# A change to a kernel

A Trainium2 kernel in raw Bass. Each change is traced through the code before it is run; then its result is given, and at the end why.

## The inputs

From the reference program:

~~~python
D_MODEL = 1024
BATCH = 1
SEQ = 256
DEPTH = 2
N_MIXERS = 2
N_MLA_LAYERS = (DEPTH + 1) // 2
N_SB_LAYERS = DEPTH // 2
BLOCK_Q = 128
EPS = 1e-6
MLA_HEADS = 8
MLA_Q_LORA = 384
MLA_KV_LORA = 256
MLA_NOPE = 128
MLA_ROPE = 64
MLA_V = 128
ROPE_THETA = 10000.0
POS_OFFSET_MAX = 4096
SB_HEADS = 8
SB_HEAD_DIM = D_MODEL // SB_HEADS
MEM_LEN = 256
MEM_HEADS = 4
MEM_HEAD_DIM = 128
D_FF = 4 * D_MODEL
NEG_BIG = -1e30
N_A_LAYERS = DEPTH // 2
N_B_LAYERS = DEPTH - N_A_LAYERS
ALPHA = (2.0 * DEPTH) ** 0.25
BETA = (8.0 * DEPTH) ** -0.25
LN_EPS = 1e-5
NEG_INF = -1e30
RET_HEADS = 4
RET_QK_DIM = D_MODEL // RET_HEADS
RET_V_DIM = 2 * D_MODEL // RET_HEADS
RET_CHUNK = 128
RET_IN = 2 * RET_HEADS * RET_QK_DIM + 2 * RET_HEADS * RET_V_DIM
NSA_HEADS = 16
NSA_GROUPS = 4
NSA_REP = NSA_HEADS // NSA_GROUPS
NSA_HEAD_DIM = D_MODEL // NSA_HEADS
N_BRANCH = 3
CMP_STRIDE = 16
CMP_LEN = 2 * CMP_STRIDE
CMP_HIDDEN = 256
SLC_BLOCK = 64
SLC_TOPK = 16
WINDOW = 512
Q_BLOCK = 128
def setup_inputs(seed=0):
    out = dict(first_inputs(seed))
    for name, value in second_inputs(seed + 1).items():
        if name != "x":
            out[name + "_2"] = value
    return out
def setup_inputs(seed=0):
    import zlib
    import numpy as np
    out = dict(_drawn_inputs(seed))
    spreads = {}
    factors = {'norm_mix': 3.725,
     'norm_cross': 8.0,
     'norm_mem': 7.554,
     'mla_g_q': 8.0,
     'mla_g_kv': 5.909,
     'ada_b_2': 3.32,
     'kv_ada_b_2': 29.213,
     'cmp_pe_2': 8.0,
     'cmp_b1_2': 62.566}
    for name, (base, spread) in spreads.items():
        noise = np.random.default_rng([zlib.crc32(name.encode()), seed]).standard_normal(out[name].shape)
        drawn = base * np.exp(spread * noise) if base else spread * noise
        out[name] = jnp.asarray(drawn.astype(out[name].dtype))
    for name, factor in factors.items():
        out[name] = (out[name] * factor).astype(out[name].dtype)
    return out
~~~

## The kernel

This version passes the check below. Parts that the changes do not touch are left out, as marked.

~~~python
import concourse.bass as bass
import numpy as np
from concourse import mybir
from contextlib import ExitStack
F32 = mybir.dt.float32
F32R = mybir.dt.float32r
I32 = mybir.dt.int32
U32 = mybir.dt.uint32
ALU = mybir.AluOpType
ACT = mybir.ActivationFunctionType
AX_X = mybir.AxisListType.X
P = 128
D = 1024
C = D // P
T = 256
TB = T // P
# ... lines 17 to 20 left out
MLA_H, Q_LORA, KV_LORA, NOPE, ROPE = 8, 384, 256, 128, 64
QC, KVC = Q_LORA // P, KV_LORA // P
SB_H, XA_H, HD = 8, 4, 128
RET_H, RET_DK, RET_DV = 4, 256, 512
NSA_H, NSA_G, NSA_D = 16, 4, 64
CMP_STRIDE, CMP_LEN, CMP_HID = 16, 32, 256
N_CMP = T // CMP_STRIDE - 1
# ... lines 28 to 32 left out
MASKED = -1e30
# ... lines 34 to 37 left out
    (1, 80, "c_2"), (2, 0, "ada_b_2"),
]
# ... lines 40 to 50 stand in the diff
UNITS = first_units()
MODS = DEPTH * 48 + 16
# ... lines 53 to 62 left out
def shape_constants():
    f = np.float32
    part = np.arange(P)
    eye = np.eye(P, dtype=f)
# ... lines 67 to 74 stand in the diff
    cmp_one = cmp_open.astype(f).reshape(P, -1)
    inv_freq = (f(ROPE_THETA) ** (-np.arange(0, ROPE, 2, dtype=f) / f(ROPE))).astype(f)
    inv_col = inv_freq[(part % ROPE) % (ROPE // 2)][:, None]
# ... lines 78 to 80 left out
    half = np.zeros((ROPE, ROPE), f)
# ... lines 82 to 84 left out
    rot = np.zeros((P, P), f)
    rot[:ROPE, :ROPE] = rot[ROPE:, ROPE:] = half
    twice = np.zeros((P, P), f)
    twice[:ROPE] = np.concatenate([np.eye(ROPE, dtype=f)] * 2, axis=1)
    rot_twice = np.zeros((P, P), f)
    rot_twice[:ROPE] = np.concatenate([half] * 2, axis=1)
    first = np.concatenate([strict, rot, twice, rot_twice], axis=1)
# ... lines 92 to 99 left out
        decay.append(np.concatenate([near, far, near], axis=1) * RET_DK ** -0.5)
# ... lines 101 to 106 left out
    def up(self, k=1):
        self.n += k
        return self.n
def build(nc, I, out):
    with ExitStack() as ctx:
        def sb(name, shape, dt=F32):
            return ctx.enter_context(nc.sbuf_tensor(name, shape, dt))
        def sem(name):
            return ctx.enter_context(nc.semaphore(name))
# ... lines 116 to 120 left out
        tile_ring = sb("tile_ring", [P, RING, D])
        w_high = sb("w_high", [P, 2, D], F32R)
        w_low = sb("w_low", [P, 2, D], F32R)
# ... lines 124 to 129 stand in the diff
        mods = sb("mods", [P, MODS + 3 * C])
        shifts = mods[:, MODS:]
        cmp_w2 = sb("cmp_w2", [P, 2, 2, NSA_D])
# ... lines 133 to 139 left out
        small = sb("small", [P, 64])
        arena = sb("arena", [P, P * T])
        ps = ctx.enter_context(nc.psum_tensor("ps", [P, 8, 512], F32))
        at = 0
        def const(n):
            nonlocal at
# ... lines 146 to 152 stand in the diff
        V_MIX, V_CROSS, V_MEM, V_MLP, V_FINAL = 0, 16, 32, 48, 64
# ... lines 154 to 158 left out
        def region(start):
            pos = [start]
            def take(*dims):
                n = int(np.prod(dims))
                ap = arena[:, pos[0]:pos[0] + n]
                pos[0] += n
                assert pos[0] <= P * T
                if len(dims) == 2:
                    ap = ap.rearrange("p (a b) -> p a b", b=dims[1])
                if len(dims) == 3:
                    ap = ap.rearrange("p (a b c) -> p a b c", b=dims[1], c=dims[2])
                return ap
            take.pos = pos
            return take
        mem = region(0)
        prob = mem(3, TB * T)
        fail = mem(2, TB * T)
        cum = mem(TB * T)
        probT = mem(2, 2 * T)
        QK = mem(2 * C, T)
        QT, KT = QK[:, 0:C, :], QK[:, C:2 * C, :]
        VT = mem(TB, D)
        oT = mem(16, T)
        sq = mem(16, T)
# ... lines 183 to 190 stand in the diff
        lat = mem(6, T)
# ... lines 192 to 202 left out
        mem = region(shared_end)
# ... lines 204 to 209 left out
        mem = region(shared_end)
        raw = mem(2, NSA_G, T)
        blk = mem(2, CMP_LEN // 2, NSA_G * N_CMP)
        b1_row = mem(2, CMP_HID)[0:1, :, :]
        hid_rows = mem(2, CMP_HID)[0:NSA_G * N_CMP, :, :]
# ... lines 215 to 220 stand in the diff
        gates = arena[:, :].rearrange("p (i t) -> p i t", t=T)
        mem = region(P * T // 2)
# ... lines 223 to 242 left out
        unit_done = sem("unit_done")
        unit_taken = sem("unit_taken")
        operand_ready = sem("operand_ready")
        dve_step = sem("dve_step")
        act_step = sem("act_step")
# ... lines 248 to 263 left out
        scores_taken = sem("scores_taken")
        exp_asked = sem("exp_asked")
        exp_done = sem("exp_done")
        tail_ready = sem("tail_ready")
        probs_ready = sem("probs_ready")
        probs_turned = sem("probs_turned")
        turned_taken = sem("turned_taken")
        out_done = sem("out_done")
        out_taken = sem("out_taken")
        hidden_ready = sem("hidden_ready")
# ... lines 274 to 279 stand in the diff
        keys_loaded = sem("keys_loaded")
# ... lines 281 to 294 left out
        def turned(b):
            return ps[:, (6, 3)[b % 2], :]
        def bank(u):
            return ps[:, u % BANKS, :]
        def bank2(u, n=T):
            return ps[:, u % BANKS, 0:2 * n].rearrange("p (a t) -> p a t", t=n)
        block = ctx.enter_context(nc.Block())
        @block.sync
        def _(sp):
# ... lines 304 to 306 left out
            freed = [None] * RING
# ... lines 308 to 482 left out
            def issue_q(i, s):
                src = w_in[:, :, 512 * (i // 2):512 * (i // 2) + 512].rearrange("p c (e n) -> p c e n", e=2)
                dst = ring[:, s, :].rearrange("p (c r e d) -> p c r e d", r=2, e=2, d=NSA_D)
                for r in range(2):
                    for e in range(2):
                        col = P * (i % 2) + NSA_D * r
                        sp.dma_start(dst[:, :, r, e, :], src[:, :, e, col:col + NSA_D]).then_inc(loaded[s], 16)
            panels(4, issue_q, by_unit())
            units.up(4)
            def issue_gate(i, s):
                sp.dma_start(ring[:, s, 0:C * 48].rearrange("p (c n) -> p c n", n=48),
                             w_in[:, :, D:D + 48]).then_inc(loaded[s], 16)
            panels(1, issue_gate, by_unit())
            units.up(1)
            w_o = I["nsa_w_o_2"][0].rearrange("(p2 e r d) n -> p2 e d r n", e=2, r=4, d=NSA_D)
            def issue_wo(i, s):
                for e in range(2):
                    sp.dma_start(ring[e * NSA_D:(e + 1) * NSA_D, s, :].rearrange("p (c n) -> p c n", n=D),
# ... lines 501 to 506 left out
            sp.wait_ge(unit_taken, units.n)
# ... lines 508 to 510 left out
        def _(pool):
# ... lines 512 to 525 left out
            for l in range(DEPTH):
# ... lines 527 to 534 left out
                wide = iota.unsqueeze(1).broadcast_to([P, 8, P])
                with pool.Fori(0, T // 16) as j:
                    for b in range(2):
                        pool.wait_ge(unit_done, j * 4 + (u0 + 2 * b - 2))
                        cols = slots[:, 1, bass.ds(j * 16 + b * 8, 8)].unsqueeze(2).broadcast_to([P, 8, P])
                        nc.gpsimd.tensor_tensor(hot_col[:, b, :, :], wide, cols, ALU.subtract).then_inc(col_diff, 1)
        @block.tensor
        def _(pe):
# ... lines 543 to 552 left out
            def open_unit():
                u = units.n
                units.up()
                if u >= BANKS:
                    pe.wait_ge(unit_taken, u - BANKS + 1)
                return u
            def all_taken():
                pe.wait_ge(unit_taken, units.n)
# ... lines 561 to 664 left out
            def open_sums(src):
# ... lines 666 to 676 stand in the diff
                    if i + 1 < n:
                        begin(i + 1)
                    if 1 <= i <= n:
                        b = items.n + i - 1
                        pe.wait_ge(probs_ready, b + 1)
                        turn(i - 1, prob[:, b % 3, :], turned(b)).then_inc(probs_turned, 1)
                    if i >= 2:
                        k, b = i - 2, items.n + i - 2
                        pe.wait_ge(turned_taken, b + 1)
                        o = outs.n + k // group
                        if k % group == 0 and o >= 1:
                            pe.wait_ge(out_taken, o)
                        mm = weigh(k, probT[:, b % 2, :], ps[:, 7, :])
                        if k % group == group - 1:
                            mm.then_inc(out_done, 1)
                items.up(n)
# ... lines 693 to 701 stand in the diff
                        mm = nc.tensor.transpose(dst[:, kb * T + b * P:kb * T + (b + 1) * P],
                                                 p[:, b * T + kb * P:b * T + (kb + 1) * P], ident)
                return mm
# ... lines 705 to 711 stand in the diff
            pe.wait_ge(rows_loaded, 16 * (len(VECTOR_ROWS) + 5))
            u = open_unit()
            for a in range(3):
                nc.tensor.transpose(bank(u)[:, a * P:(a + 1) * P], vec_rows[:, a, :], ident)
            nc.tensor.transpose(bank(u)[:, 384:384 + 2 * CMP_LEN], pe_rows[:, :],
                                ident[0:2 * CMP_LEN, 0:2 * CMP_LEN]).then_inc(unit_done, 1)
# ... lines 718 to 776 left out
            nc.tensor.matmul(bank(u)[:, T:2 * T], rot_twice[0:ROPE, :], kpe[0:ROPE, :], start=True, stop=True).then_inc(unit_done, 1)
            for i in range(4):
                u = open_unit()
                nc.tensor.matmul(bank(u)[:, 0:T], rot, qpe[:, i, :], start=True, stop=True).then_inc(unit_done, 1)
            wait_operand()
# ... lines 782 to 793 stand in the diff
            def cross_and_mlp(l):
# ... lines 795 to 800 left out
                def scores(h, dst):
# ... lines 802 to 805 left out
                def weigh(h, pT, dst):
# ... lines 807 to 823 left out
            wait_operand()
# ... lines 825 to 835 stand in the diff
            norms = Count()
# ... lines 837 to 849 left out
            def peer(l):
# ... lines 851 to 872 left out
                def turn(k, j):
# ... lines 874 to 1004 left out
            for i in range(4):
# ... lines 1006 to 1011 left out
                                              start=c == 0, stop=c == C - 1)
# ... lines 1013 to 1051 stand in the diff
            layer_norm()
            wait_operand()
# ... lines 1054 to 1060 left out
        def _(act):
            stats, items, steps, relus = Count(), Count(), Count(), Count()
            split, pairs, row_highs, opens = Count(), Count(), Count(), Count()
            A = nc.scalar.activation
            def deviation(widths, eps):
                act.wait_ge(stats_done, stats.up())
# ... lines 1067 to 1100 stand in the diff
                    act.wait_ge(unit_done, j * BANKS + (u0 + q + 1))
                    if begun or q >= 2:
                        act.wait_ge(hidden_ready, j * BANKS + (r0 + q - 1))
                    A(relu[:, q % 2, :], ps[:, (u0 + q) % BANKS, :], ACT.Relu).then_inc(unit_taken, 1)
# ... lines 1105 to 1135 left out
            def high_rows(src, count, rows0):
                n0, r0 = split.n, row_highs.n
# ... lines 1138 to 1158 left out
            A(c_wide, c_wide, ACT.Silu).then_inc(c_ready, 1)
            act.wait_ge(trig_asked, 1)
            A(cosT, trig[:, 0, :], ACT.Sin)
            A(sinT, trig[:, 1, :], ACT.Sin).then_inc(trig_ready, 1)
# ... lines 1163 to 1169 stand in the diff
            deviation([D], eps_rms)
            act.wait_ge(unit_done, UNITS["sb"] + 4)
            high_columns(8, UNITS["sb"] + 4)
            for i in range(SB_H + 1):
# ... lines 1174 to 1186 stand in the diff
            deviation([D], eps_rms)
            norms = Count()
            def layer_norm(m=None, high=False):
                n = norms.up() - 1
                for b in range(C // 2):
                    act.wait_ge(centered, n * C // 2 + b + 1)
                    pair = slice(2 * b, 2 * b + 2)
                    A(sq[:, pair, :], hT[:, pair, :], ACT.Square).then_inc(squared, 1)
# ... lines 1195 to 1253 left out
            act.wait_ge(unit_done, UNITS["retention"] + 8)
            high_columns(16, UNITS["retention"] + 8)
            act.wait_ge(unit_taken, UNITS["groups"])
            A(gT, gT, ACT.Silu).then_inc(silu_ready, 1)
# ... lines 1258 to 1262 left out
            layer_norm(M_KV)
            for c in range(2):
                act.wait_ge(panel_used, ROWS["compression"] + 2 * (c + 1))
# ... lines 1266 to 1272 stand in the diff
            layer_norm()
        @block.vector
        def _(v):
            units, steps, means, items, outs = (Count() for _ in range(5))
# ... lines 1277 to 1280 left out
            def settle(k=1):
                v.wait_ge(dve_step, steps.up(k))
            def take(count, op, n=1):
                if count >= 2 * BANKS and count % BANKS == 0:
                    u0 = units.n
                    with v.Fori(0, count // BANKS) as j:
                        for k in range(BANKS):
                            v.wait_ge(unit_done, j * BANKS + (u0 + k + 1))
                            op(j * BANKS + k, u0 + k).then_inc(unit_taken, 1)
                    units.up(count)
                else:
                    for i in range(count):
                        v.wait_ge(unit_done, units.up())
                        op(i, units.n - 1).then_inc(unit_taken, 1)
            def copy_pair(dst):
                return lambda i, u: V.tensor_copy(dst[:, bass.ds(i * 2, 2), :], bank2(u))
# ... lines 1297 to 1356 left out
            def rms_apply(dst, src, col, chunks=C):
                v.wait_ge(std_ready, stds.up())
                V.reciprocal(rstd[:, 0:T], std[:, 0:T]).then_inc(dve_step, 1)
# ... lines 1360 to 1364 left out
            def residual(panels):
                v.wait_ge(panel_used, bare.up(panels))
                for b in range(4):
                    pair = hT[:, 2 * b:2 * b + 2, :]
# ... lines 1369 to 1408 stand in the diff
            def attend(n, group, pre, post, out, lift=None):
                for i in range(n + 3):
                    if i >= 3 and (i - 3) % group == group - 1:
                        lift_out(out(i - 3))
                    if i < n:
                        pre(i)
                    if 1 <= i <= n:
                        post(i - 1)
# ... lines 1417 to 1425 stand in the diff
            V.tensor_copy(vecs[:, :], ps[:, 0, 0:384]).then_inc(unit_taken, 1)
            take(4, copy_pair(hT))
# ... lines 1428 to 1432 left out
            V.tensor_scalar(pos_f, pos_f, inv_col, None, ALU.mult).then_inc(dve_step, 1)
            settle()
            turns, wide = pe_tmp[:, 0:T], float(1.5 * 2 ** 23)
            V.tensor_scalar(turns, pos_f, float(1.0 / (2 * np.pi)), None, ALU.mult).then_inc(dve_step, 1)
            settle()
            V.tensor_scalar(turns, turns, wide, None, ALU.add).then_inc(dve_step, 1)
# ... lines 1439 to 1460 left out
            V.tensor_copy(lat[:, 4, :], ps[:, (units.n - 1) % BANKS, 0:T]).then_inc(unit_taken, 1)
            v.wait_ge(unit_taken, units.n)
            operand(V.tensor_tensor(sq[:, 0:5, :], lat[:, 0:5, :], lat[:, 0:5, :], ALU.mult))
            v.wait_ge(std_ready, stds.up())
            V.reciprocal(rstd[:, :], std[:, :]).then_inc(dve_step, 1)
            settle()
            for c in range(QC + KVC):
                a = c >= QC
                ins = V.scalar_tensor_tensor(lat[:, c, :], lat[:, c, :], vecs[:, V_GQ + c:V_GQ + c + 1],
                                             rstd[:, a * T:(a + 1) * T], ALU.mult, ALU.mult)
# ... lines 1471 to 1478 stand in the diff
                    h = 4 * i + 2 * pair
                    take(1, lambda _, u: V.tensor_copy(KT[:, h:h + 2, :], bank2(u)))
# ... lines 1481 to 1483 left out
            for i in range(5):
                v.wait_ge(unit_done, units.up())
                z = bank(units.n - 1)
                if i == 0:
                    V.tensor_tensor(kpe, z[:, 0:T], cosT, ALU.mult).then_inc(dve_step, 1)
                    V.tensor_tensor(pe_tmp[:, 0:T], z[:, T:2 * T], sinT, ALU.mult).then_inc(unit_taken, 1)
                    dst = kpe
                else:
                    dst = qpe[:, i - 1, :]
                    V.tensor_tensor(dst, dst, cosT, ALU.mult).then_inc(dve_step, 1)
                    V.tensor_tensor(pe_tmp[:, 0:T], z[:, 0:T], sinT, ALU.mult).then_inc(unit_taken, 1)
                settle()
                v.wait_ge(unit_taken, units.n)
                ins = V.tensor_tensor(dst, dst, pe_tmp[:, 0:T], ALU.add)
                if i < 4:
# ... lines 1499 to 1505 stand in the diff
                m0 = made.n
                each = a * RING
                def beside(k, j):
                    for i in range(a):
# ... lines 1510 to 1512 left out
                        V.scalar_tensor_tensor(z, z, 1.0, c_wide, ALU.mult, ALU.mult,
                                               accum_out=mods[:, bass.ds(m, 1)]).then_inc(mod_used, 1)
                return beside
            def modulations():
                v.wait_ge(mod_used, MODS)
                V.tensor_tensor(mods[:, 0:M_KV], mods[:, 0:M_KV], vecs[:, V_ADAB:V_ADAB + M_KV], ALU.add).then_inc(dve_step, 1)
# ... lines 1519 to 1533 left out
            def cross_and_mlp(l):
                square(hT[:, :, :])
# ... lines 1536 to 1543 stand in the diff
                settle()
# ... lines 1545 to 1565 left out
            take(4, copy_tokens(VT))
            operand(rms_apply(mn, memT, V_MEM + 8))
# ... lines 1568 to 1591 stand in the diff
            cross_and_mlp(1)
# ... lines 1593 to 1600 left out
            def layer_norm(g, n, panels, high=False):
                V.tensor_scalar(hT[:, :, :], hT[:, :, :], ALPHA, None, ALU.mult).then_inc(dve_step, 1)
# ... lines 1603 to 1614 left out
                for b in range(C // 2):
                    pair = hT[:, 2 * b:2 * b + 2, :]
# ... lines 1617 to 1768 left out
            for h in range(RET_H):
                own = oT[:, 4 * h:4 * h + 4, :]
# ... lines 1771 to 1794 left out
            for c in range(2):
                for g in range(NSA_G):
                    for odd in range(2):
                        half = slice(odd * NSA_D, (odd + 1) * NSA_D)
                        mine = g // 2 * 2 + (g % 2 ^ odd)
                        for part in range(2):
                            at = part * CMP_STRIDE
                            src = raw[half, c, mine, at:at + N_CMP * CMP_STRIDE].rearrange("p (n l e) -> p e l n", e=2, l=CMP_STRIDE // 2)
                            pe_term = peT[half, c, at:at + CMP_STRIDE].rearrange("p (l e) -> p e l", e=2)[:, odd, :]
                            ins = V.tensor_tensor(
                                blk[half, c, at // 2:at // 2 + CMP_STRIDE // 2, g * N_CMP:(g + 1) * N_CMP], src[:, odd, :, :],
                                pe_term.unsqueeze(2).broadcast_to([NSA_D, CMP_STRIDE // 2, N_CMP]), ALU.add)
            operand(ins)
# ... lines 1808 to 1832 stand in the diff
            operand(layer_norm(48 + 40, 3, P))
            for b in range(TB):
# ... lines 1835 to 1840 left out
def kernel(**inputs):
# ... lines 1842 to 1845 left out
    turned = [inputs["ada_w_2"][0].T, inputs["ada_w_2"][1].T, inputs["kv_ada_w_2"].T]
# ... lines 1847 to 1854 left out
~~~

## The check

Each version is built for the chip and then run in the instruction-level simulator with its race detector on. The run must end, and the outputs must be finite and agree with the reference within bounds. A version can fail by a data race, a semaphore race, a deadlock, NaN or inf, wrong values, a read of memory that it has not written, or a refusal by the build. The simulator fills memory that was never written with NaN and refuses most reads of bytes that still belong to an earlier tile.

## Change 1, to the kernel above

~~~diff
--- before.py
+++ after.py
@@ -40,11 +40,13 @@
 RING = 4
 PANEL = 2048
 BANKS = 4
+CAUSAL_SPANS = ((0, P), (P, 3 * P))
+FULL_SPANS = ((0, T), (T, 2 * T))
 def first_units():
     start, n = {}, 0
     for name, count in (("setup", 9), ("mla", 24), ("cross0", 6), ("mlp0", 16), ("sb", 12),
                         ("cross1", 6), ("mlp1", 16), ("retention", 24), ("groups", 12), ("route0", 22),
-                        ("weigh0", T // 4), ("shared", 11), ("nsa", 5), ("route1", 22), ("weigh1", T // 4)):
+                        ("weigh0", T // 4), ("shared", 11), ("nsa", 9), ("route1", 22), ("weigh1", T // 4)):
         start[name] = n
         n += count
     return start
@@ -67,8 +69,9 @@
     iota = np.broadcast_to(np.arange(P, dtype=f), (P, P))
     q = part[:, None, None] + P * np.arange(TB)[None, :, None]
     k = np.arange(T)[None, None, :]
-    causal = np.where(q >= k, 0.0, MASKED).astype(f).reshape(P, TB * T)
+    causal = np.where(q >= k, 0.0, MASKED).astype(f).reshape(P, TB * T)[:, 0:P]
     strict = np.where(q > k, 0.0, MASKED).astype(f).reshape(P, TB * T)
+    strict = np.concatenate([strict[:, 0:P], strict[:, T:2 * T]], axis=1)
     end = np.arange(N_CMP)[None, None, :] * CMP_STRIDE + CMP_LEN - 1
     cmp_open = (end <= q)
     cmp_bias = np.where(cmp_open, 0.0, MASKED).astype(f).reshape(P, -1)
@@ -124,6 +127,8 @@
         x_high = sb("x_high", [P, C, T], F32R)
         x_low = sb("x_low", [P, C, T], F32R)
         keep = sb("keep", [P, I["keep_const"].shape[1]])
+        ident_r = sb("ident_r", [P, P], F32R)
+        causal_r = sb("causal_r", [P, P], F32R)
         vecs = sb("vecs", [P, 3 * P])
         pe_rows = sb("pe_rows", [2 * CMP_LEN, 2 * NSA_D])
         peT = sb("peT", [P, 2, CMP_LEN])
@@ -146,7 +151,7 @@
             at += n
             return keep[:, at - n:at]
         ident, iota, ones, zeros = const(P), const(P), const(P), const(P)
-        causal = const(TB * T)
+        causal = const(P)
         cmp_bias, cmp_one = const(TB * N_CMP), const(TB * N_CMP)
         inv_col = const(1)
         eps_rms, eps_ln = const(1), const(1)
@@ -183,8 +188,8 @@
         shared_end = mem.pos[0]
         memT = mem(C, T)
         mn = mem(C, T)
-        first = mem(TB * T + 3 * P)
-        strict, rot, twice, rot_twice = first[:, 0:512], first[:, 512:640], first[:, 640:768], first[:, 768:896]
+        first = mem(6 * P)
+        strict, rot, twice, rot_twice = first[:, 0:3 * P], first[:, 3 * P:4 * P], first[:, 4 * P:5 * P], first[:, 5 * P:6 * P]
         pos_f, cosT, sinT, trig = mem(T), mem(T), mem(T), mem(2, T)
         qpe, kpe = mem(4, T), mem(T)
         pe_tmp = mem(2 * T)
@@ -215,6 +220,9 @@
         cmp_hid = mem(2, 2, NSA_G * N_CMP)
         kT_cmp = mem(NSA_G * N_CMP)
         v_cmp = mem(NSA_G, NSA_D)
+        pick = mem(TB, NSA_H, 32)
+        pickT = mem(NSA_G, T)
+        pick_top, pick_sum = mem(TB, NSA_H), mem(TB, NSA_H)
         kT_slc, kT_win = mem(2, T), mem(2, T)
         v_slc, v_win = mem(TB, NSA_G * NSA_D), mem(TB, NSA_G * NSA_D)
         gate = mem(TB, NSA_H * 3)
@@ -274,6 +282,11 @@
         silu_ready = sem("silu_ready")
         b1_loaded = sem("b1_loaded")
         cmp_ready = sem("cmp_ready")
+        mask_ready = sem("mask_ready")
+        pick_cleared = sem("pick_cleared")
+        pick_scored = sem("pick_scored")
+        pick_raised = sem("pick_raised")
+        pick_weighed = sem("pick_weighed")
         u_turned = sem("u_turned")
         tile_loaded = [sem(f"tile_loaded{s}") for s in range(RING)]
         tile_used = sem("tile_used")
@@ -666,11 +679,16 @@
                 for b in range(4, 8):
                     mm = nc.tensor.matmul(ps[:, b, :], zeros, src[:, 0:2, :], start=True, stop=True, skip_group_check=True)
                 mm.then_inc(sums_open, 1)
-            def attend(n, group, scores, turn, weigh):
+            def masked(mm, dst):
+                for lo in (0, 2 * P):
+                    mm = nc.tensor.matmul(dst[:, lo:lo + P], ident_r[:, :], causal_r[:, :], start=False, stop=True,
+                                          skip_group_check=True)
+                return mm
+            def attend(n, group, scores, turn, weigh, freed=(exp_done, 0)):
                 def begin(i):
                     a = items.n + i
-                    if a >= 2:
-                        pe.wait_ge(scores_taken, a - 1)
+                    if a - 1 > freed[1]:
+                        pe.wait_ge(freed[0], a - 1 - freed[1])
                     scores(i, ps[:, 4 + a % 2, :]).then_inc(scores_done, 1)
                 begin(0)
                 for i in range(n + 2):
@@ -693,9 +711,9 @@
                 outs.up(n // group)
                 pe.wait_ge(out_taken, outs.n)
             def turn_causal(k, p, dst):
-                nc.tensor.transpose(dst[:, 0:P], p[:, 0:P], ident)
-                nc.tensor.transpose(dst[:, P:T], p[:, T:T + P], ident)
-                return nc.tensor.transpose(dst[:, T + P:2 * T], p[:, T + P:2 * T], ident)
+                for lo in (0, P, 2 * P):
+                    mm = nc.tensor.transpose(dst[:, lo:lo + P], p[:, lo:lo + P], ident)
+                return mm
             def turn_full(k, p, dst):
                 for kb in range(2):
                     for b in range(TB):
@@ -705,7 +723,7 @@
             def weigh_causal(v):
                 def body(k, pT, dst):
                     nc.tensor.matmul(dst[:, 0:T], v(k, 0), pT[:, 0:T], start=True, stop=True)
-                    return nc.tensor.matmul(dst[:, P:T], v(k, 1), pT[:, T + P:2 * T], start=False, stop=True,
+                    return nc.tensor.matmul(dst[:, P:T], v(k, 1), pT[:, T:T + P], start=False, stop=True,
                                             skip_group_check=True)
                 return body
             pe.wait_ge(const_loaded, 32)
@@ -782,12 +800,14 @@
             wait_operand()
             def mla_scores(h, dst):
                 half = slice(ROPE * (h % 2), ROPE * (h % 2) + ROPE)
-                for b in range(TB):
+                for b, (lo, hi) in enumerate(CAUSAL_SPANS):
                     blk_q = slice(b * P, (b + 1) * P)
-                    nc.tensor.matmul(dst[:, b * T:(b + 1) * T], QT[:, h, blk_q], KT[:, h, :], start=True, stop=False)
-                    mm = nc.tensor.matmul(dst[:, b * T:(b + 1) * T], qpe[half, h // 2, blk_q], kpe[half, :],
-                                          start=False, stop=True)
-                return mm
+                    nc.tensor.matmul(dst[:, lo:hi], QT[:, h, blk_q], KT[:, h, 0:hi - lo], start=True, stop=False,
+                                     skip_group_check=True)
+                    mm = nc.tensor.matmul(dst[:, lo:hi], qpe[half, h // 2, blk_q], kpe[half, 0:hi - lo],
+                                          start=False, stop=True, skip_group_check=True)
+                return masked(mm, dst)
+            pe.wait_ge(mask_ready, 2)
             attend(MLA_H, 1, mla_scores, turn_causal,
                    weigh_causal(lambda h, kb: VT[:, kb, h * HD:(h + 1) * HD]))
             out_rows(4, oT)
@@ -825,11 +845,12 @@
             split_columns(8)
             all_taken()
             def sb_scores(h, dst):
-                for b in range(TB):
-                    mm = nc.tensor.matmul(dst[:, b * T:(b + 1) * T], QT[:, h, b * P:(b + 1) * P], KT[:, h, :],
+                for b, (lo, hi) in enumerate(CAUSAL_SPANS):
+                    mm = nc.tensor.matmul(dst[:, lo:hi], QT[:, h, b * P:(b + 1) * P], KT[:, h, 0:hi - lo],
                                           start=True, stop=True)
                 return mm
-            attend(SB_H, 1, sb_scores, turn_causal, weigh_causal(lambda h, kb: VT[:, kb, h * HD:(h + 1) * HD]))
+            attend(SB_H, 1, sb_scores, turn_causal, weigh_causal(lambda h, kb: VT[:, kb, h * HD:(h + 1) * HD]),
+                   freed=(scores_taken, items.n))
             split_rows(oT, C)
             cross_and_mlp(1)
             squares([range(C)])
@@ -1013,39 +1034,55 @@
                 mm.then_inc(unit_done, 1)
             stream(1, token_major(xn, 48))
             all_taken()
-            def nsa_item(i):
-                pair, e, kind = i // 6, (i // 3) % 2, i % 3
-                group = 2 * (pair // 4) + e
-                return pair, e, kind, group, slice(e * NSA_D, (e + 1) * NSA_D)
+            def place(head):
+                group = head // 4
+                pair, e = 4 * (group // 2) + head % 4, group % 2
+                return pair, group, slice(e * NSA_D, (e + 1) * NSA_D)
+            for e in range(2):
+                u = open_unit()
+                for b in range(TB):
+                    for k in range(8):
+                        pair, g, half = place(8 * (k // 4) + 4 * e + k % 4)
+                        at = (b * 8 + k) * N_CMP
+                        mm = nc.tensor.matmul(bank(u)[:, at:at + N_CMP], QT[half, pair, b * P:(b + 1) * P],
+                                              kT_cmp[half, g * N_CMP:(g + 1) * N_CMP], start=True, stop=True)
+                mm.then_inc(unit_done, 1)
+            pe.wait_ge(pick_cleared, 1)
+            pe.wait_ge(pick_weighed, 1)
+            for i in range(2):
+                u = open_unit()
+                for gh in range(2):
+                    for b in range(TB):
+                        at, h0 = gh * T + b * P, 8 * i + 4 * gh
+                        mm = nc.tensor.transpose(bank(u)[:, at:at + P],
+                                                 pick[:, b, h0:h0 + 4, :].rearrange("p h n -> p (h n)"), ident)
+                mm.then_inc(unit_done, 1)
+            all_taken()
+            def nsa_head(i):
+                pair, e = i // 4, (i // 2) % 2
+                return 8 * (pair // 4) + 4 * e + pair % 4
             def nsa_scores(i, dst):
-                pair, e, kind, g, half = nsa_item(i)
-                for b in range(TB):
-                    if kind == 2:
-                        keys = kT_cmp[half, g * N_CMP:(g + 1) * N_CMP]
-                        o = dst[:, b * N_CMP:(b + 1) * N_CMP]
-                    else:
-                        keys = (kT_slc, kT_win)[kind][half, g // 2, :]
-                        o = dst[:, b * T:(b + 1) * T]
-                    mm = nc.tensor.matmul(o, QT[half, pair, b * P:(b + 1) * P], keys, start=True, stop=True)
+                pair, g, half = place(nsa_head(i))
+                keys = (kT_slc, kT_win)[i % 2][half, g // 2, :]
+                for b, (lo, hi) in enumerate(CAUSAL_SPANS):
+                    mm = nc.tensor.matmul(dst[:, lo:hi], QT[half, pair, b * P:(b + 1) * P], keys[:, 0:hi - lo],
+                                          start=True, stop=True, skip_group_check=True)
+                return masked(mm, dst)
+            def nsa_weigh(i, pT, dst):
+                head = nsa_head(i)
+                pair, g, half = place(head)
+                v = (v_slc, v_win)[i % 2]
+                cols = slice(g * NSA_D, (g + 1) * NSA_D)
+                nc.tensor.matmul(dst[half, 0:T], v[:, 0, cols], pT[:, 0:T], start=i % 2 == 0, stop=True,
+                                 skip_group_check=True)
+                mm = nc.tensor.matmul(dst[half, P:T], v[:, 1, cols], pT[:, T:T + P], start=False, stop=True,
+                                      skip_group_check=True)
+                if i % 2 == 1:
+                    r0 = 32 * (head % 4)
+                    mm = nc.tensor.matmul(dst[half, 0:T], v_cmp[r0:r0 + N_CMP, g, :], pickT[r0:r0 + N_CMP, 2 * (g % 2) + g // 2, :],
+                                          start=False, stop=True, skip_group_check=True)
                 return mm
-            def nsa_turn(i, p, dst):
-                if i % 3 != 2:
-                    return turn_causal(i, p, dst)
-                for b in range(TB):
-                    mm = nc.tensor.transpose(dst[0:N_CMP, b * P:(b + 1) * P], p[:, b * N_CMP:(b + 1) * N_CMP], ident)
-                return mm
-            def nsa_weigh(i, pT, dst):
-                pair, e, kind, g, half = nsa_item(i)
-                if kind == 2:
-                    return nc.tensor.matmul(dst[half, 0:T], v_cmp[0:N_CMP, g, :], pT[0:N_CMP, 0:T],
-                                            start=False, stop=True, skip_group_check=True)
-                v = (v_slc, v_win)[kind]
-                cols = slice(g * NSA_D, (g + 1) * NSA_D)
-                nc.tensor.matmul(dst[half, 0:T], v[:, 0, cols], pT[:, 0:T], start=kind == 0, stop=True,
-                                 skip_group_check=True)
-                return nc.tensor.matmul(dst[half, P:T], v[:, 1, cols], pT[:, T + P:2 * T], start=False, stop=True,
-                                        skip_group_check=True)
-            attend(3 * NSA_H, 6, nsa_scores, nsa_turn, nsa_weigh)
+            attend(2 * NSA_H, 4, nsa_scores, turn_causal, nsa_weigh)
             out_rows(4, oT, 2)
             layer_norm()
             peer(1)
@@ -1067,34 +1104,25 @@
                 for a, n in enumerate(widths):
                     ins = A(std[:, a * T:(a + 1) * T], ps[:, 7, a * T:(a + 1) * T], ACT.Sqrt, bias=eps, scale=1.0 / n)
                 ins.then_inc(std_ready, 1)
-            def exponentials(n, width, causal_only):
-                a0 = items.n
+            def exponentials(n, spans):
+                a0, width = items.n, spans[-1][1]
                 for i in range(n + 2):
                     if i >= 2:
-                        a, w = a0 + i - 2, width(i - 2)
+                        a = a0 + i - 2
                         act.wait_ge(probs_turned, a + 1)
-                        dst, src = probT[:, a % 2, :], turned(a)
-                        if w != T:
-                            ins = A(dst[0:w, 0:T], src[0:w, 0:T], ACT.Copy)
-                        elif causal_only:
-                            A(dst[:, 0:T], src[:, 0:T], ACT.Copy)
-                            ins = A(dst[:, T + P:2 * T], src[:, T + P:2 * T], ACT.Copy)
-                        else:
-                            ins = A(dst, src, ACT.Copy)
-                        ins.then_inc(turned_taken, 1)
+                        A(probT[:, a % 2, 0:width], turned(a)[:, 0:width], ACT.Copy).then_inc(turned_taken, 1)
                     if i < n:
                         a = a0 + i
                         act.wait_ge(exp_asked, a + 1)
-                        w = width(i)
-                        for b in range(TB):
-                            p = prob[:, a % 3, b * w:(b + 1) * w]
-                            ins = A(p, p, ACT.Exp, bias=small[:, 4 * (a % 2) + b:4 * (a % 2) + b + 1],
+                        for b, (lo, hi) in enumerate(spans):
+                            ins = A(prob[:, a % 3, lo:hi], ps[:, 4 + a % 2, lo:hi], ACT.Exp,
+                                    bias=small[:, 4 * (a % 2) + b:4 * (a % 2) + b + 1],
                                     accum_out=small[:, 4 * (a % 2) + 2 + b:4 * (a % 2) + 3 + b])
                         ins.then_inc(exp_done, 1)
                 items.up(n)
             def cross_and_mlp(l, u0, rows0):
                 deviation([D], eps_rms)
-                exponentials(XA_H, lambda i: T, False)
+                exponentials(XA_H, FULL_SPANS)
                 deviation([D], eps_rms)
                 r0 = relus.n
                 def relu_of(q, j, begun):
@@ -1163,7 +1191,9 @@
             deviation([D], eps_rms)
             deviation([Q_LORA, KV_LORA], eps_rms)
             deviation([D], eps_rms)
-            exponentials(MLA_H, lambda i: T, True)
+            A(ident_r[:, :], ident, ACT.Copy).then_inc(mask_ready, 1)
+            A(causal_r[:, :], causal, ACT.Copy).then_inc(mask_ready, 1)
+            exponentials(MLA_H, CAUSAL_SPANS)
             opens.up()
             cross_and_mlp(0, UNITS["mlp0"], ROWS["mlp0"])
             deviation([D], eps_rms)
@@ -1174,13 +1204,14 @@
                 if i < SB_H:
                     a = items.n + i
                     act.wait_ge(exp_asked, a + 1)
-                    A(fail[:, a % 2, :], fail[:, a % 2, :], ACT.Exp).then_inc(act_step, 1)
+                    f = fail[:, a % 2, 0:3 * P]
+                    A(f, f, ACT.Exp).then_inc(act_step, 1)
                     act.wait_ge(act_step, steps.up())
-                    A(fail[:, a % 2, :], fail[:, a % 2, :], ACT.Ln, bias=1.0).then_inc(exp_done, 1)
+                    A(f, f, ACT.Ln, bias=1.0).then_inc(exp_done, 1)
                 if i >= 1:
                     a = items.n + i - 1
                     act.wait_ge(tail_ready, i)
-                    A(prob[:, a % 3, :], prob[:, a % 3, :], ACT.Exp).then_inc(probs_ready, 1)
+                    A(prob[:, a % 3, 0:3 * P], prob[:, a % 3, 0:3 * P], ACT.Exp).then_inc(probs_ready, 1)
             items.up(SB_H)
             high_rows(oT, C, ROWS["sb"])
             cross_and_mlp(1, UNITS["mlp1"], ROWS["mlp1"])
@@ -1266,7 +1297,9 @@
                 A(hid_rows[:, c, :], ps[0:NSA_G * N_CMP, 4 + c, 0:CMP_HID], ACT.Gelu_apprx_tanh).then_inc(cmp_ready, 1)
             act.wait_ge(unit_taken, UNITS["route1"])
             A(gate, gate, ACT.Sigmoid).then_inc(silu_ready, 1)
-            exponentials(3 * NSA_H, lambda i: N_CMP if i % 3 == 2 else T, True)
+            act.wait_ge(pick_scored, 1)
+            A(pick[:, :, :, 0:N_CMP], pick[:, :, :, 0:N_CMP], ACT.Exp).then_inc(pick_raised, 1)
+            exponentials(2 * NSA_H, CAUSAL_SPANS)
             opens.up()
             layer_norm(48 + 24, high=True)
             peer(1)
@@ -1369,40 +1402,31 @@
                     ins = V.tensor_tensor(pair, ps[:, 4 + b, :].rearrange("p (a t) -> p a t", t=T), pair, ALU.add)
                 ins.then_inc(dve_step, 1)
                 settle()
-            def soft_pre(i, scale, bias, w=T):
+            def soft_pre(i, spans):
                 a = items.n + i
-                p = prob[:, a % 3, 0:TB * w]
                 v.wait_ge(scores_done, a + 1)
-                src = ps[:, 4 + a % 2, 0:TB * w]
-                if bias is None:
-                    V.tensor_scalar(p, src, scale, None, ALU.mult).then_inc(scores_taken, 1)
-                else:
-                    V.scalar_tensor_tensor(p, src, scale, bias, ALU.mult, ALU.add).then_inc(scores_taken, 1)
-                v.wait_ge(scores_taken, a + 1)
-                top = small[:, 16 + 2 * (a % 2):18 + 2 * (a % 2)]
-                V.tensor_reduce(top, p.rearrange("p (b k) -> p b k", k=w), AX_X, ALU.max).then_inc(dve_step, 1)
-                settle()
-                V.tensor_scalar(small[:, 4 * (a % 2):4 * (a % 2) + 2], top, -1.0, None, ALU.mult).then_inc(exp_asked, 1)
-            def soft_post(i, w=T, gates_of=None, one=None):
+                for b, (lo, hi) in enumerate(spans):
+                    at = 4 * (a % 2) + b
+                    ins = V.tensor_reduce(small[:, at:at + 1], ps[:, 4 + a % 2, lo:hi], AX_X, ALU.max, negate=True)
+                ins.then_inc(exp_asked, 1)
+            def soft_post(i, spans, gates_of=None):
                 b = items.n + i
-                p = prob[:, b % 3, 0:TB * w].rearrange("p (b k) -> p b k", k=w)
                 v.wait_ge(exp_done, b + 1)
                 total = small[:, 4 * (b % 2) + 2:4 * (b % 2) + 4]
                 inv = small[:, 20 + 2 * (b % 2):22 + 2 * (b % 2)]
-                if one is not None:
-                    V.tensor_tensor(p, p, one.rearrange("p (b k) -> p b k", k=w), ALU.mult)
                 V.reciprocal(inv, total).then_inc(dve_step, 1)
                 settle()
-                if gates_of is not None:
-                    V.tensor_tensor(inv, inv, gates_of, ALU.mult).then_inc(dve_step, 1)
-                    settle()
-                V.tensor_tensor(p, p, inv.unsqueeze(2).broadcast_to([P, TB, w]), ALU.mult).then_inc(probs_ready, 1)
+                for a, (lo, hi) in enumerate(spans):
+                    p = prob[:, b % 3, lo:hi]
+                    if gates_of is None:
+                        ins = V.tensor_scalar(p, p, inv[:, a:a + 1], None, ALU.mult)
+                    else:
+                        ins = V.tensor_scalar(p, p, inv[:, a:a + 1], gates_of(a), ALU.mult, ALU.mult)
+                ins.then_inc(probs_ready, 1)
             def lift_turned(i):
                 b = items.n + i
                 v.wait_ge(probs_turned, b + 1)
-                dst, src = probT[:, b % 2, :], turned(b)
-                V.tensor_copy(dst[:, 0:T], src[:, 0:T])
-                V.tensor_copy(dst[:, T + P:2 * T], src[:, T + P:2 * T]).then_inc(turned_taken, 1)
+                V.tensor_copy(probT[:, b % 2, 0:3 * P], turned(b)[:, 0:3 * P]).then_inc(turned_taken, 1)
             def lift_out(dst):
                 v.wait_ge(out_done, outs.up())
                 V.tensor_copy(dst, ps[:, 7, 0:T]).then_inc(out_taken, 1)
@@ -1417,9 +1441,11 @@
                     if lift and 2 <= i < n + 2:
                         lift(i - 2)
                 items.up(n)
-            def softmax_heads(n, scale, bias):
-                attend(n, 1, lambda i: soft_pre(i, scale, bias), soft_post,
+            def softmax_heads(n, spans):
+                attend(n, 1, lambda i: soft_pre(i, spans), lambda i: soft_post(i, spans),
                        lambda i: oT[:, i, :])
+            def scaled_pair(dst, scale):
+                return lambda i, u: V.tensor_scalar(dst[:, bass.ds(i * 2, 2), :], bank2(u), scale, None, ALU.mult)
             v.wait_ge(unit_done, units.up())
             V.tensor_copy(peT[:, :, :],
                           ps[:, 0, 384:384 + 2 * CMP_LEN].rearrange("p (c l) -> p c l", l=CMP_LEN))
@@ -1471,8 +1497,9 @@
             operand(ins)
             square(memT, C)
             for i in range(4):
-                take(1, lambda _, u: V.tensor_copy(QT[:, 2 * i:2 * i + 2, :], bank2(u)))
-                take(1, lambda _, u: V.tensor_copy(qpe[:, i, :], bank(u)[:, 0:T]))
+                scale = float((NOPE + ROPE) ** -0.5)
+                take(1, lambda _, u: V.tensor_scalar(QT[:, 2 * i:2 * i + 2, :], bank2(u), scale, None, ALU.mult))
+                take(1, lambda _, u: V.tensor_scalar(qpe[:, i, :], bank(u)[:, 0:T], scale, None, ALU.mult))
             operand(rms_apply(mn, memT, V_MEM))
             for i in range(2):
                 for pair in range(2):
@@ -1499,7 +1526,7 @@
                     ins.then_inc(dve_step, 1)
                     settle()
             operand(ins)
-            softmax_heads(MLA_H, float((NOPE + ROPE) ** -0.5), causal)
+            softmax_heads(MLA_H, CAUSAL_SPANS)
             residual(4)
             made = Count()
             def modulation(a):
@@ -1536,8 +1563,8 @@
                 take(2, copy_pair(KT))
                 operand(rms_apply(xn, hT, V_CROSS + 8 * l))
                 take(2, copy_tokens(VT))
-                take(2, copy_pair(QT))
-                softmax_heads(XA_H, float(HD ** -0.5), None)
+                take(2, scaled_pair(QT, float(HD ** -0.5)))
+                softmax_heads(XA_H, FULL_SPANS)
                 residual(2)
                 square(hT[:, :, :])
                 rms_apply(whole_x, hT, V_MLP + 8 * l).then_inc(dve_step, 1)
@@ -1568,24 +1595,24 @@
             low_columns(8, lambda i, u: V.tensor_copy(QK[:, bass.ds(i * 2, 2), :], bank2(u)))
             def sb_pre(i):
                 a = items.n + i
-                p = prob[:, a % 3, :]
+                p = prob[:, a % 3, 0:3 * P]
                 v.wait_ge(scores_done, a + 1)
-                V.scalar_tensor_tensor(p, ps[:, 4 + a % 2, :], float(HD ** -0.5), strict,
+                V.scalar_tensor_tensor(p, ps[:, 4 + a % 2, 0:3 * P], float(HD ** -0.5), strict,
                                        ALU.mult, ALU.add).then_inc(scores_taken, 1)
-                v.wait_ge(scores_taken, a + 1)
-                V.scalar_tensor_tensor(fail[:, a % 2, :], p, -1.0, p, ALU.mult, ALU.min).then_inc(exp_asked, 1)
+                v.wait_ge(scores_taken, i + 1)
+                V.scalar_tensor_tensor(fail[:, a % 2, 0:3 * P], p, -1.0, p, ALU.mult, ALU.min).then_inc(exp_asked, 1)
             def sb_post(i):
                 a = items.n + i
-                p, f = prob[:, a % 3, :], fail[:, a % 2, :]
+                p, f = prob[:, a % 3, 0:3 * P], fail[:, a % 2, 0:3 * P]
                 v.wait_ge(exp_done, a + 1)
                 V.scalar_tensor_tensor(f, p, 0.0, f, ALU.max, ALU.add).then_inc(dve_step, 1)
                 settle()
-                for b in range(TB):
-                    ins = V.tensor_tensor_scan(cum[:, b * T:(b + 1) * T][:, ::-1], ones[:, 0:1].broadcast_to([P, T]),
-                                               f[:, b * T:(b + 1) * T][:, ::-1], 0.0, ALU.mult, ALU.subtract)
+                for lo, hi in CAUSAL_SPANS:
+                    ins = V.tensor_tensor_scan(cum[:, lo:hi][:, ::-1], ones[:, 0:1].broadcast_to([P, hi - lo]),
+                                               f[:, lo:hi][:, ::-1], 0.0, ALU.mult, ALU.subtract)
                 ins.then_inc(dve_step, 1)
                 settle()
-                V.tensor_tensor(p, p, cum, ALU.add).then_inc(tail_ready, 1)
+                V.tensor_tensor(p, p, cum[:, 0:3 * P], ALU.add).then_inc(tail_ready, 1)
             attend(SB_H, 1, sb_pre, sb_post, lambda i: oT[:, i, :], lift_turned)
             low_rows(oT, C)
             residual(C)
@@ -1808,25 +1835,50 @@
             bare.up(4)
             take(1, lambda i, u: V.tensor_copy(cmp_hid, bank(u)[:, 0:4 * NSA_G * N_CMP].rearrange("p (c f n) -> p c f n", c=2, f=2)))
             take(1, lambda i, u: V.tensor_copy(kT_cmp, bank(u)[:, 0:NSA_G * N_CMP]))
-            take(1, lambda i, u: V.tensor_copy(v_cmp[0:N_CMP, :, :],
-                                               ps[0:N_CMP, u % BANKS, 0:NSA_G * NSA_D].rearrange("p (g d) -> p g d", d=NSA_D)))
+            def lift_values(i, u):
+                src = ps[0:N_CMP, u % BANKS, 0:NSA_G * NSA_D].rearrange("p (g d) -> p g d", d=NSA_D)
+                for r0 in range(0, P, 32):
+                    ins = V.tensor_copy(v_cmp[r0:r0 + N_CMP, :, :], src)
+                return ins
+            take(1, lift_values)
+            V.memset(pick, 0.0).then_inc(pick_cleared, 1)
+            v.wait_ge(pick_cleared, 1)
             operand(modulate(48))
-            take(4, copy_pair(QT))
+            take(4, scaled_pair(QT, float(NSA_D ** -0.5)))
             take(1, lambda i, u: V.tensor_copy(gate, bank2(u, 48)))
+            wide = [P, TB, NSA_H, N_CMP]
+            slot = pick[:, :, :, 0:N_CMP]
+            open_to = cmp_bias.rearrange("p (b n) -> p b n", n=N_CMP).unsqueeze(2).broadcast_to([P, TB, 8, N_CMP])
+            take(2, lambda i, u: V.tensor_tensor(
+                slot[:, :, 8 * i:8 * i + 8, :],
+                bank(u)[:, 0:TB * 8 * N_CMP].rearrange("p (b h n) -> p b h n", b=TB, n=N_CMP), open_to, ALU.add))
+            v.wait_ge(unit_taken, units.n)
+            V.tensor_reduce(pick_top, slot, AX_X, ALU.max).then_inc(dve_step, 1)
+            settle()
+            V.tensor_tensor(slot, slot, pick_top.unsqueeze(3).broadcast_to(wide), ALU.subtract).then_inc(pick_scored, 1)
+            v.wait_ge(pick_raised, 1)
+            V.tensor_reduce(pick_sum, slot, AX_X, ALU.add).then_inc(dve_step, 1)
+            settle()
+            V.reciprocal(pick_sum, pick_sum).then_inc(dve_step, 1)
             v.wait_ge(silu_ready, silus.up())
-            scale = float(NSA_D ** -0.5)
-            def nsa_pre(i):
-                if i % 3 == 2:
-                    soft_pre(i, scale, cmp_bias, N_CMP)
-                else:
-                    soft_pre(i, scale, causal)
+            settle()
+            by_half = gate.rearrange("p b (g e r k) -> p b e g r k", e=2, r=4, k=3)
+            for e in range(2):
+                own = pick_sum[:, :, 8 * e:8 * e + 8].rearrange("p b (g r) -> p b g r", r=4)
+                ins = V.tensor_tensor(own, own, by_half[:, :, e, :, :, 0], ALU.mult)
+            ins.then_inc(dve_step, 1)
+            settle()
+            open_rows = cmp_one.rearrange("p (b n) -> p b n", n=N_CMP)[:, :, 0:1].broadcast_to([P, TB, NSA_H])
+            V.tensor_tensor(pick_sum, pick_sum, open_rows, ALU.mult).then_inc(dve_step, 1)
+            settle()
+            V.tensor_tensor(slot, slot, pick_sum.unsqueeze(3).broadcast_to(wide), ALU.mult).then_inc(pick_weighed, 1)
+            take(2, copy_pair(pickT))
             def nsa_post(k):
-                pair, e, kind = k // 6, (k // 3) % 2, k % 3
+                pair, e = k // 4, (k // 2) % 2
                 head = 8 * (pair // 4) + 4 * e + pair % 4
-                branch = (1, 2, 0)[kind]
-                small_kind = kind == 2
-                soft_post(k, N_CMP if small_kind else T, gate[:, :, 3 * head + branch], cmp_one if small_kind else None)
-            attend(3 * NSA_H, 6, nsa_pre, nsa_post, lambda k: oT[:, k // 6, :])
+                at = 3 * head + 1 + k % 2
+                soft_post(k, CAUSAL_SPANS, lambda b: gate[:, b, at:at + 1])
+            attend(2 * NSA_H, 4, lambda i: soft_pre(i, CAUSAL_SPANS), nsa_post, lambda k: oT[:, k // 4, :])
             layer_norm(48 + 16, 2, 4, high=True).then_inc(dve_step, 1)
             settle()
             peer(1)
~~~

### Trace

1. The hunks in order.
- Constants: `CAUSAL_SPANS`, `FULL_SPANS`; the "nsa" unit count goes 5 to 9; causal shrinks to 128 columns, strict to 384.
- Buffers: `ident_r`, `causal_r` (F32R), `pick`, `pickT`, `pick_top`, `pick_sum`; semaphores `mask_ready`, `pick_cleared`, `pick_scored`, `pick_raised`, `pick_weighed`.
- PE: `masked`, `attend` with `freed`, packed three-block score layouts in banks 4/5 and 6/3, new compressed branch in four units.
- ACT: exponentials read PSUM directly and write `prob`; mask copies; SB on 384 columns; one Exp on `pick`.
- DVE: negated max from PSUM, scaling moved into Q, `lift_values` in four copies, the compressed softmax, 32 attend items in groups of 4.

2. Constant layout. `strict` is 128 + 256 = 384 columns, and `first` is 384 + 3·128 = 768 = `mem(6 * P)`. The slices 0:384, 384:512, 512:640, 640:768 fit. `causal` keeps columns 0:128, the diagonal block of query block 0, and `const(P)` takes the same width. The host concatenation of `keep_const` is left out.

3. Can scores for item a overwrite bank 4+a%2 too early? `begin` waits `exp_done >= a-1` when a ≥ 2. For a=0 and 1 there is no wait; for a=2 it waits 1, the exponential of item 0, the last reader of bank 4. The DVE max read comes before `exp_asked`, hence before that exponential. In SB, `freed=(scores_taken, items.n)` with items.n = 8+4 = 12: i=0,1 no wait, i=2 waits 1, i=7 waits 6. DVE now waits `scores_taken, i + 1`, and only `sb_pre` increments it in the printed code. SB still raises `exp_done` eight times, so cross1 starts at a=20 with 20 already counted. The counts agree.

4. Who protects `prob[:, a % 3]`, now first written by ACT? At trip i ACT waits `probs_turned, a0+i-1`, so item a-2's transpose, and item a-3's before it, have completed. For `small`: the pre of a+2 follows the post of a, which waited `exp_done`. For `probT`: `turn(a)` follows `weigh(a-2)` on PE, whose matmuls complete in order, so the ACT copy of item a is safe.

5. `mask_ready`: ACT adds 1 twice after its third deviation, and PE waits 2 before the MLA attend. PE has already issued the sums that feed those deviations, as the old `exponentials` call at the same place also needed. No cycle appears here.

6. Does `masked` accumulate? In `mla_scores`, b=0 writes dst[:, 0:128] with `start=True`, then adds the rope term. b=1 then writes dst[:, 128:384] with `start=True`. The Trainium skill's page on PSUM states that a first matmul clears the written bits of the whole 2 KiB bank in the quadrants it writes. All four quadrants are written, so bits of columns 0:128 become clear. The `start=False` mask matmul on 0:128 therefore overwrites the scores with the mask; on 256:384 the bits are set and it adds. Block 0 in MLA would attend uniformly over its open keys. The values remain finite (the row maximum is 0), so this is a wrong-value fault that shows only when outputs are compared. `nsa_scores` repeats it.

7. The compressed branch, indices. Slot 8e+k holds head 8(k//4)+4e+k%4, so slot block 2e+k//4 equals 2(g%2)+g//2, the index `nsa_weigh` uses in `pickT`. The transposed row is 32·(head%4)+n, matching `r0`; `lift_values` fills v_cmp at 0, 32, 64, 96, legal row-tile starts. In `by_half` the gate order (g, r) matches slot 8e+4g+r. The memset fills pad columns, so the transposes read no unwritten data. DVE operands have at most three free dimensions and one PSUM input. These close.

8. The compressed branch, waits. Let N = UNITS["nsa"]. PE opens units N..N+3 (Q), N+4 (gate), N+5 and N+6 (pick scores), then
`pe.wait_ge(pick_weighed, 1)`, then N+7 and N+8 (transposes). So the nine units match the new count and UNITS["route1"] = N+9.
The ACT side is:
`act.wait_ge(unit_taken, UNITS["route1"])`
`A(gate, gate, ACT.Sigmoid).then_inc(silu_ready, 1)`
`act.wait_ge(pick_scored, 1)`
`A(pick...Exp).then_inc(pick_raised, 1)`
The first line is an unchanged context line. Before, it meant N+5, "the gate has been lifted". It now means N+9.

9. Can `unit_taken` reach N+9 while ACT stands there? DVE takes four Q units (N+4), the gate (N+5) and two pick-score units (N+7). It then subtracts the maximum, raises `pick_scored`, and stops at `v.wait_ge(pick_raised, 1)`. Only ACT raises `pick_raised`, after its wait for N+9. The remaining two increments come from `take(2, copy_pair(pickT))`, which stands after `pick_raised`, after `silu_ready` and after `pick_weighed` in DVE's program, and needs the PE transposes. PE stands at `pick_weighed`, which DVE raises only past `pick_raised`.
So ACT needs N+9 with the value at N+7; DVE needs ACT; PE needs DVE. No engine in the cycle can move.

10. Could the absolute count differ, so that N+9 is met early? The old threshold had to cover the gate's lift for the sigmoid to be ordered after DVE's copy into `gate`, so the old value was no lower than the count at the gate. The new one is four higher, and only two units are taken after the gate before DVE blocks. The constant therefore stays unreachable by at least two. PE's `open_unit` waits do not help: unit N+7 is never opened.

11. Remaining places. The sync program still counts `units.up(4)` and `units.up(1)` for this section, with no added 4; the uses after that are partly left out, so nothing is concluded. The arena sum is not formed here, and `region` asserts it.

12. Forecast. Two faults stand. The bank-wide clear in step 6 spoils values in MLA, but it is finite and would be noticed only at the comparison. The wait cycle in steps 8 to 10 holds on every schedule and stops the run in the NSA layer before any output is complete. ACT, DVE and PE should be found waiting on `unit_taken`, `pick_raised` and `pick_weighed`; the expected first failure is a deadlock.

Verdict before the run: it deadlocks (chance of passing: 3 in 100).

### Result

The version deadlocked.

~~~text
DeadlockException: Deadlock detected!
simulate(): machine quiescent with 21 timeline(s) still parked — deadlock:
  core 0 I-1247: parked on SemWait { wait: SyncWait { sync_type: semaphore, id: 159, ant_name: Some("high_ready"), wait_mode: sem_ge_reg, wait_value: None, wait_reg: Some("Pool_tmp_1244") }, receive_overhead_ns: 35 }
  core 0 I-12807: parked on SemWait { wait: SyncWait { sync_type: semaphore, id: 149, ant_name: Some("pick_raised"), wait_mode: sem_ge_imm, wait_value: Some(1), wait_reg: None }, receive_overhead_ns: 7 }
  core 0 I-5747: parked on SemWait { wait: SyncWait { sync_type: semaphore, id: 150, ant_name: Some("pick_weighed"), wait_mode: sem_ge_imm, wait_value: Some(1), wait_reg: None }, receive_overhead_ns: 12 }
  core 0 I-9274: parked on SemWait { wait: SyncWait { sync_type: semaphore, id: 110, ant_name: Some("unit_taken"), wait_mode: sem_ge_imm, wait_value: Some(231), wait_reg: None }, receive_overhead_ns: 8 }
[cut]
~~~

## Trying a fix

Steps 8 to 10 found it: ACT waits `unit_taken` 231, DVE `pick_raised`, PE `pick_weighed`; the message is cut. ACT must wait for the gate alone, `UNITS["nsa"] + 5`. Sync's section count likely needs the same four units. Step 6's mask must precede the second bank clear.

~~~diff
--- before.py
+++ after.py
@@ -507,5 +507,5 @@
                              w_in[:, :, D:D + 48]).then_inc(loaded[s], 16)
             panels(1, issue_gate, by_unit())
-            units.up(1)
+            units.up(5)
             w_o = I["nsa_w_o_2"][0].rearrange("(p2 e r d) n -> p2 e d r n", e=2, r=4, d=NSA_D)
             def issue_wo(i, s):
@@ -680,9 +680,7 @@
                     mm = nc.tensor.matmul(ps[:, b, :], zeros, src[:, 0:2, :], start=True, stop=True, skip_group_check=True)
                 mm.then_inc(sums_open, 1)
-            def masked(mm, dst):
-                for lo in (0, 2 * P):
-                    mm = nc.tensor.matmul(dst[:, lo:lo + P], ident_r[:, :], causal_r[:, :], start=False, stop=True,
-                                          skip_group_check=True)
-                return mm
+            def masked(dst, hi):
+                return nc.tensor.matmul(dst[:, hi - P:hi], ident_r[:, :], causal_r[:, :], start=False, stop=True,
+                                        skip_group_check=True)
             def attend(n, group, scores, turn, weigh, freed=(exp_done, 0)):
                 def begin(i):
@@ -807,5 +805,6 @@
                     mm = nc.tensor.matmul(dst[:, lo:hi], qpe[half, h // 2, blk_q], kpe[half, 0:hi - lo],
                                           start=False, stop=True, skip_group_check=True)
-                return masked(mm, dst)
+                    mm = masked(dst, hi)
+                return mm
             pe.wait_ge(mask_ready, 2)
             attend(MLA_H, 1, mla_scores, turn_causal,
@@ -1068,5 +1067,6 @@
                     mm = nc.tensor.matmul(dst[:, lo:hi], QT[half, pair, b * P:(b + 1) * P], keys[:, 0:hi - lo],
                                           start=True, stop=True, skip_group_check=True)
-                return masked(mm, dst)
+                    mm = masked(dst, hi)
+                return mm
             def nsa_weigh(i, pT, dst):
                 head = nsa_head(i)
@@ -1296,5 +1296,5 @@
                 act.wait_ge(panel_used, ROWS["compression"] + 2 * (c + 1))
                 A(hid_rows[:, c, :], ps[0:NSA_G * N_CMP, 4 + c, 0:CMP_HID], ACT.Gelu_apprx_tanh).then_inc(cmp_ready, 1)
-            act.wait_ge(unit_taken, UNITS["route1"])
+            act.wait_ge(unit_taken, UNITS["nsa"] + 5)
             A(gate, gate, ACT.Sigmoid).then_inc(silu_ready, 1)
             act.wait_ge(pick_scored, 1)
~~~

DVE reaches five units past `UNITS["nsa"]` before it needs `pick_raised`, so ACT can run and the cycle opens. Each mask now adds onto its own block while that block's written bits are set; the second `start=True` clears bits of a finished block only. The risk lies in the left-out sync lines, whose unit count is inferred, and in compressed-branch values that no run has yet reached. Chance of passing: 77 in 100.

The patched version passed the check.

The run confirms that the cycle is open and the outputs agree; the patched version was not run on a chip. The patch cures the deadlock and keeps the whole change. The mask reordering was not tested alone. `units.up(5)` guesses at left-out sync lines: no run shows that the four extra units were needed.

## Why change 1 failed

The rule comes from the code: each engine runs its waits in program order, so the increments that a wait needs must not themselves depend on what the waiting engine does after that wait. Before the change "nsa" held 5 units, so `UNITS["route1"]` was also the count at the gate's lift, and no lift up to that count depended on what ACT does after this wait.

The second rule comes from the Trainium skill's page on PSUM: a matmul that opens a group clears the written bits of its whole bank in the quadrants it writes, so a later addition to an earlier span overwrites it. Before the change each span's group ended before the next `start=True`, and DVE added the mask.

A chip would hang too: the cycle is in the program's semaphores, and the Trainium skill's page on debugging hangs names unsatisfiable waits as a cause.

The trace in hindsight. The forecast was right. Steps 8 to 10 decided it, and the three semaphores predicted in step 12 are among those parked. Step 6's second fault, the bank-wide clear before the masks, rests on the PSUM page. Its effect was not seen, since the failing run stopped before any output was compared. The patched version lacks it: `mm = masked(dst, hi)` masks each span before the next span's `start=True`. Steps 2 and 11 leave points to lines not shown. The patched version's pass leaves open whether the sync program's count had to change.

To carry over. When a change enlarges a section of a running unit count, recheck every unedited wait that uses the next section's start as this section's end: the increments it counts must not depend on what the waiting engine does after the wait.
